# A change to a kernel

A Trainium2 kernel in Tile. Each change is traced through the code before it is run; then its result is given, and at the end why.

## The inputs

From the reference program:

~~~python
D_MODEL = 1024
BATCH = 1
SEQ = 256
DEPTH = 2
BLOCK = 128
NORM_EPS = 1e-6
SWA_WINDOW = 128
SWA_HEADS = 4
SWA_KV_HEADS = 2
SWA_HEAD_DIM = 64
CONV_WIDTH = 256
CONV_K = 3
MLA_HEADS = 4
MLA_Q_RANK = 256
MLA_KV_RANK = 128
MLA_NOPE_DIM = 64
MLA_ROPE_DIM = 32
MLA_V_DIM = 64
ROPE_THETA = 10000.0
SB_HEADS = 4
SB_HEAD_DIM = 64
GROUP_WIDTH = 256
N_GROUPS = 4
D_MIX = GROUP_WIDTH * N_GROUPS
A_Q = SWA_HEADS * SWA_HEAD_DIM
A_KV = SWA_KV_HEADS * SWA_HEAD_DIM
SB_W = SB_HEADS * SB_HEAD_DIM
IN_SIZES = (A_Q, A_KV, A_KV,
            CONV_WIDTH, CONV_WIDTH, CONV_WIDTH,
            MLA_Q_RANK, MLA_KV_RANK, MLA_ROPE_DIM,
            SB_W, SB_W, SB_W,
            D_MIX)
D_IN = int(sum(IN_SIZES))
SPLIT_IDX = [int(v) for v in np.cumsum(IN_SIZES)[:-1]]
N_META = 16
DN_HEADS = 4
DN_DK = 128
DN_DV = 128
DN_KEY = DN_HEADS * DN_DK
DN_VAL = DN_HEADS * DN_DV
CONV_W = 4
CHUNK = 64
SA_HEADS = 8
SA_DH = 64
SA_W = SA_HEADS * SA_DH
IDX_HEADS = 8
IDX_DH = 64
K_MAX = 256
def setup_inputs(seed=0):
    out = dict(first_inputs(seed))
    for name, value in second_inputs(seed + 1).items():
        if name != "x":
            out[name + "_2"] = value
    return out
def setup_inputs(seed=0):
    import zlib
    import numpy as np
    out = dict(_drawn_inputs(seed))
    spreads = {}
    factors = {'attn_sinks': 2.828,
     'conv_b': 4.582,
     'mla_q_norm': 2.947,
     'dn_norm_g_2': 8.0,
     'b_grp_2': 8.0,
     'b_rtr_2': 7.144}
    for name, (base, spread) in spreads.items():
        noise = np.random.default_rng([zlib.crc32(name.encode()), seed]).standard_normal(out[name].shape)
        drawn = base * np.exp(spread * noise) if base else spread * noise
        out[name] = __import__('jax').numpy.asarray(drawn.astype(out[name].dtype))
    for name, factor in factors.items():
        out[name] = (out[name] * factor).astype(out[name].dtype)
    return out
~~~

## The kernel

This version passes the check below. Parts that the changes do not touch are left out, as marked.

~~~python
import numpy as np
import concourse.bass as bass
import concourse.tile as tile
from concourse import mybir
F = mybir.dt.float32
FR = mybir.dt.float32r
BF = mybir.dt.bfloat16
I32 = mybir.dt.int32
AF = mybir.ActivationFunctionType
OP = mybir.AluOpType
AX = mybir.AxisListType
PSUM = bass.MemoryType.PSUM
NEG = -1.0e30
D = 1024
TM1 = 256
CAP = 64
MAIN = 64
EPS = 1e-6
WARM0 = 20
ASIDE = ({0: (0,), 1: (), 2: ()}, {1: (), 2: ()})
EARLY = (0, 0), (0, 1)
RING2 = 12, 13
FIRSTW = 3
PIECE = 512
# ... lines 25 to 27 left out
GORD = (1, 3, 2, 0)
SEQ = (1, "conv", 3, 2, 0)
PAIRS = [*range(0, 16), *range(32, 48), *range(16, 32), *range(48, 64)]
SWAP = [(i + 16) % 32 for i in range(32)]
# ... lines 32 to 43 left out
    same = (j // 64) == (i // 64)
# ... lines 45 to 53 left out
    pair = np.array(PAIRS)[np.arange(128) % 64][None, :]
# ... lines 55 to 66 left out
_C = _consts()
MASKS = ["lt", "causal_neg", "window_neg", "dn_a", "dn_l", "lev1", "lev2", "lev4", "lev8", "lev16", "lev32", "lev1t", "ident"]
FIRST = ["freq", "eps6", "one", "ident"]
# ... lines 70 to 73 left out
NFIRST = sum(_COFF[_k][1] for _k in FIRST)
CONST = np.concatenate([_C[_k] for _k in _COFF], 1)
CMASK = np.concatenate([_C[_k] for _k in MASKS], 1)
# ... lines 77 to 89 left out
TT = ((0, 16), (16, 144), (144, 272))
ALPHA = float((2.0 * 2) ** 0.25)
def _cols(w, idx):
    return w[:, idx].reshape(8, 128, len(idx)).transpose(1, 0, 2).reshape(128, -1)
# ... lines 94 to 172 left out
class K:
    def __init__(self, tc, ins, outs):
        self.tc, self.nc, self.ins, self.outs = tc, tc.nc, ins, outs
        self.flip = 0
        self.ring = 4
    def c(self, name):
        o, n = _COFF[name]
        return self.cst[:, o:o + n]
    def b(self, name):
        o = MASKS.index(name) * 128
        return self.mask[:, o:o + 128]
    def ps(self, tag="ps"):
        return self.pp.tile([128, 512], F, name=tag, tag=tag, bufs=4)
    def sb(self, pool):
        def make(shape, name, dt=F, tag=None, bufs=1):
            n = int(np.prod(shape[1:])) * (2 if dt == BF else 4) * bufs
            self.rec[tag or name] = max(n, self.rec.get(tag or name, 0))
            return pool.tile(shape, dt, name=name, tag=tag or name, bufs=bufs)
        self.rec = {}
        return make
    def evac(self, out, in_, eng=None):
        nc = self.nc
        if eng is None:
            self.flip ^= 1
            eng = "a" if self.flip else "v"
        if eng == "a":
            nc.scalar.copy(out, in_)
        else:
            nc.vector.tensor_copy(out, in_)
    def setup(self, ctx):
        nc, tc = self.nc, self.tc
        self.cp = ctx.enter_context(tc.tile_pool(name="const", bufs=1))
        self.wp = ctx.enter_context(tc.tile_pool(name="wring", bufs=1))
        self.rp = ctx.enter_context(tc.tile_pool(name="resid", bufs=1))
        x = [self.rp.tile([128, 1024], F, name=f"x{t}", tag=f"h{t + 1}") for t in range(2)]
        self.pp = ctx.enter_context(tc.tile_pool(name="psum", bufs=4, space=PSUM))
        self.cst = self.cp.tile([128, CONST.shape[1]], F, name="cst")
        self.pos_i = self.cp.tile([128, 2], I32, name="pos_i")
        self.vec1 = [self.cp.tile([128, V1N], F, name=f"vec1_{l}") for l in range(2)]
        self.vec2 = [self.cp.tile([128, V2N], F, name=f"vec2_{l}") for l in range(2)]
# ... lines 213 to 216 left out
        nc.sync.dma_start(x[1], self.ins["x"][1])
        self.small = self.sb(self.cp)
        self.h0 = self.rp.tile([128, 1024], F, name="h0", tag="h0")
        self.junk = self.cp.tile([128, 512], BF, name="junk")
        self.ident = self.c("ident")
        self.mask = self.cp.tile([128, CMASK.shape[1]], BF, name="mask")
        self.identb, self.causb, self.windb = self.b("ident"), self.b("causal_neg"), self.b("window_neg")
        self.onesb = self.cp.tile([128, 128], BF, name="onesb")
        nc.vector.memset(self.onesb, 1.0)
        self.zerob = self.cp.tile([128, 128], BF, name="zerob")
        nc.vector.memset(self.zerob, 0.0)
        self.mhalf = self.cp.tile([128, 8], F, name="mhalf")
        nc.vector.memset(self.mhalf, -0.5)
        return x
    def warm(self, n):
        p = self.ps().rearrange("p (i c) -> p i c", i=4)
        for i in range(n):
            m = self.nc.tensor.matmul(p, self.zerob, self.zerob[:, None, :].to_broadcast([128, 4, 128]), start=True, stop=True)
            self.tc.keep_in_program_order(m)
    def late(self, raw):
        nc = self.nc
        nc.sync.dma_start(self.cst[:, NFIRST:], self.ins["cst"][:, NFIRST:])
        nc.sync.dma_start(self.vec1[1], self.ins["vec1"][1])
        nc.sync.dma_start(self.h0[:16], self.ins["meta"])
        for l in range(2):
            nc.sync.dma_start(self.vec2[l], self.ins["vec2"][l])
        nc.sync.dma_start(raw, self.ins["cmask"])
        nc.vector.tensor_copy(self.mask, raw)
    def wtile(self, src, cols, k=8):
        w = self.wp.tile([128, 2048], F, name="w", tag="w", bufs=self.ring)
        self.nc.sync.dma_start(w[:, :k * cols], src)
        return w[:, :k * cols].rearrange("p (k c) -> p k c", k=k)
    def wsplit(self, sb, src, cols, k=8, tags=None, aside=0):
        nc = self.nc
        n = k * cols
        w = self.wp.tile([128, 2048], F, name="w", tag="w", bufs=self.ring)
        nc.sync.dma_start(w[:, :n], src)
        if tags:
            hi, lo = (sb([128, 2048], t, FR) for t in tags)
# ... lines 256 to 258 left out
        for a in range(0, n, step):
            b = min(a + step, n)
            nc.scalar.copy(hi[:, a:b], w[:, a:b])
            m = b if aside == 2 else a if aside else a + (b - a) * 3 // 4
            if m > a:
                nc.vector.tensor_sub(lo[:, a:m], w[:, a:m], hi[:, a:m].bitcast(F))
            if m < b:
                nc.gpsimd.tensor_sub(lo[:, m:b], w[:, m:b], hi[:, m:b].bitcast(F))
        v = lambda x: x[:, :n].rearrange("p (k c) -> p k c", k=k)
        return v(hi), v(lo)
    def act_set(self, name):
        return self.tc.keep_in_program_order(self.nc.scalar.preload_act_table_set(name)).ins
    def rsqrt(self, out, in_, scale, eps, mul=1.0):
        nc = self.nc
        nc.scalar.activation(out, in_, AF.Ln, bias=self.c(eps)[:in_.shape[0]], scale=scale)
        nc.scalar.activation(out, out, AF.Exp, scale=-0.5)
    def rope_tables1(self, tmp):
        nc = self.nc
        self.cs1 = self.cp.tile([128, 2, 2, 16], F, name="cs1")
# ... lines 278 to 300 left out
    def block1(self, x):
        with self.tc.tile_pool(name="act1", bufs=1, reuse_waits="tile") as ap:
# ... lines 303 to 320 left out
    def sums1(self, sb, x, t):
        ss = sb([128, 2], "ss", bufs=2)
        for hf in range(2):
            self.nc.scalar.activation(sb([128, 512], "junkx", BF, tag="bc"), x[t][:, hf * 512:(hf + 1) * 512], AF.Square,
                                      accum_out=ss[:, hf:hf + 1])
        return ss
    def rs1(self, sb, ss, n=128, eps=EPS):
        nc = self.nc
        b = sb([128, 1], "rsb", bufs=3)[:n]
        nc.vector.tensor_scalar(b, ss[:n, 0:1], 1.0 / D, eps, op0=OP.mult, op1=OP.add)
        rs = sb([128, 1], "rs", bufs=3)[:n]
        nc.scalar.activation(rs, ss[:n, 1:2], AF.Ln, bias=b, scale=1.0 / D)
        self.rooted = nc.scalar.activation(rs, rs, AF.Exp, scale=-0.5)
        return rs
    def scale1(self, sb, x, t, first=False):
# ... lines 336 to 363 left out
    def layer1(self, l, x, sb):
# ... lines 365 to 368 left out
        V = lambda k, i=0: vec[:, V1OFF[k] + i:V1OFF[k] + i + 1]
# ... lines 370 to 376 left out
        def unit(u):
# ... lines 378 to 389 left out
            return ready[u]
        def fm(u, half, p=None):
            w = unit(u)
            p = self.ps("mm")[:, :256] if p is None else p
            c = slice(half * 128, half * 128 + 128)
            for j, (a, b) in enumerate(((w[0], hh), (w[0], hl), (w[1], hh))):
                for k in range(8):
                    nc.tensor.matmul(p, a[:, k, c], b[:, k], start=j == 0 and k == 0, stop=j == 2 and k == 7)
            return p
        def tm(u, t, n):
            w = unit(u)
            p = self.ps("mm")[:, :n]
            s = slice(t * 128, (t + 1) * 128)
            for j, (a, b) in enumerate(((hh, w[0]), (hl, w[0]), (hh, w[1]))):
                for k in range(8):
                    nc.tensor.matmul(p, a[:, k, s], b[:, k], start=j == 0 and k == 0, stop=j == 2 and k == 7)
            return p
# ... lines 407 to 420 left out
        for i, (u, half) in enumerate(((0, 0), (0, 1), (1, 0))):
# ... lines 422 to 450 left out
        def gate(g):
            p = self.ps("mm")
            for i in range(2):
                fm(9 + g, i, p[:, i * 256:(i + 1) * 256])
                if i:
                    self.silu(sg[:, 2 * g:2 * g + 2].rearrange("p i q -> p (i q)"), p, sb([128, 512], "ge"))
                yield
            here.add(("g", g))
# ... lines 459 to 463 left out
                bc = sb([128, 256], "bc")
# ... lines 465 to 491 left out
        def wait(*names):
            while not all(n in here for n in names):
                yield
# ... lines 495 to 515 left out
        def softmax(t, ps, scale, sinks):
            P = (k4("P1") if t else k2("P0")).rearrange("p (h k) -> p h k", h=4)
# ... lines 518 to 520 left out
            nm = sb([128, 4], "nm", bufs=4)
# ... lines 522 to 566 left out
        def attend():
# ... lines 568 to 603 left out
            for i in range(2):
                H = slice(i, 4, 2)
# ... lines 606 to 642 left out
            for hp in range(2):
                H = slice(2 * hp, 2 * hp + 2)
# ... lines 645 to 672 left out
            def c_terms(h):
                r = slice(64 * (h % 2), 64 * (h % 2) + 64)
                return [(qn[r, h // 2], kn[r, h // 2]), (qr[r, h // 2], kr[r])]
# ... lines 676 to 695 left out
            def a_terms(h):
                r = slice(64 * (h // 2), 64 * (h // 2) + 64)
                return [(aq[r, h % 2], ak[r])]
# ... lines 699 to 706 left out
        def norms():
            for g in GORD:
                yield from wait(g, ("g", g))
                finish(g)
                yield
# ... lines 712 to 718 left out
        gm = self.wp.tile([128, 2048], F, name="gm", tag="w", bufs=self.ring) if l else None
        gpost = gm[:, :1024] if l else sb([128, 1024], "gpost")
        src = self.ins["npost"]
# ... lines 722 to 729 left out
                        acc[t, hf] = self.ps("mm")
# ... lines 731 to 737 left out
        def sums(t, hf, ss):
            p = acc[t, hf]
            nc.scalar.activation(self.junk, p, AF.Square, accum_out=ss[:, hf:hf + 1])
            nc.vector.tensor_mul(mx[t][:, hf * 512:(hf + 1) * 512], p, gpost[:, hf * 512:(hf + 1) * 512])
        def add(t, ss):
            rs = self.rs1(small, ss)
            for hf in range(2):
                c = slice(hf * 512, (hf + 1) * 512)
                nc.vector.scalar_tensor_tensor(x[t][:, c], mx[t][:, c], rs, x[t][:, c], op0=OP.mult, op1=OP.add)
# ... lines 747 to 765 left out
        def post():
            sums(1, 0, ssq[1])
            add(1, ssq[1])
        return post
    def silu(self, out, p, e):
        nc = self.nc
        nc.scalar.activation(e, p, AF.Exp, scale=-1.0)
        nc.scalar.activation(e, e, AF.Ln, bias=self.c("one")[:e.shape[0]])
        nc.scalar.activation(e, e, AF.Exp, scale=-1.0)
        nc.vector.tensor_mul(out, e, p)
    def rpow(self, out, in_, scale, eps):
        nc = self.nc
        n = in_.shape[0]
        nc.gpsimd.tensor_scalar(out, in_, scale, eps, op0=OP.mult, op1=OP.add)
        nc.gpsimd.tensor_tensor(out, out, self.mhalf[:n, :in_.shape[1]], op=OP.pow)
    def rows(self, dst, l, name):
        src = self.ins["rows2"]
        off = src.offset + (l * 4 + ROWS2.index(name)) * 1024
        self.nc.scalar.dma_start(dst, bass.AP(tensor=src.tensor, offset=off, ap=[[0, 128], [512, 2], [1, 512]]))
        return [dst[:, 0], dst[:, 1]]
    def turned(self, h, tiles):
        res = {}
        for t in tiles:
            n = TT[t][1] - TT[t][0]
            for q in range(2):
                p = res[t, q] = self.ps()
                for c in range(4):
                    self.nc.tensor.transpose(p[:, c * 128:c * 128 + n], h[t][:n, (4 * q + c) * 128:(4 * q + c + 1) * 128],
                                             self.ident[:n, :n])
        return res
    def transposed(self, dst, h, tiles, lo=None, eng=None, got=None):
        nc = self.nc
        for (t, q), p in (got or self.turned(h, tiles)).items():
            a, b = TT[t]
            v = p.rearrange("p (c n) -> p c n", c=4)[:, :, :b - a]
            o = dst[:, 4 * q:4 * q + 4, a:b]
            if lo is None:
                self.evac(o, v, eng)
            else:
                nc.scalar.copy(o, v)
                nc.vector.tensor_sub(lo[:, 4 * q:4 * q + 4, a:b], v, o.bitcast(F))
    def spreads(self, u, s, n, between=None):
        nc = self.nc
        nm, q = s[:n, 2:3], s[:, 3:5]
        nc.vector.tensor_scalar(nm, s[:n, 0:1], s[:n, 1:2], -1.0 / D, op0=OP.add, op1=OP.mult)
        for hf in range(2):
            nc.scalar.activation(self.junk[:n], u[hf][:n], AF.Square, bias=nm, accum_out=q[:n, hf:hf + 1])
        if between:
            between(nm)
        return nm, self.rs1(self.small, q, n, 1e-5)
    def layernorm(self, items, g, b):
        nc = self.nc
        todo = []
        def scale(o, v, n, nm, aside):
            for hf in range(2):
                if hf not in aside:
                    nc.vector.scalar_tensor_tensor(o[hf], v[hf], nm, g[hf][:n], op0=OP.add, op1=OP.mult)
        for out, u, s, n, spread, aside in items:
            v, o = [x[:n] for x in u], [out[:n, hf * 512:(hf + 1) * 512] for hf in range(2)]
            nm, rs = spread or self.spreads(u, s, n, lambda nm: scale(o, v, n, nm, aside))
            for hf in aside:
                nb = s[:n, 5:6]
                nc.gpsimd.tensor_mul(nb, nm, rs)
                nc.scalar.activation(v[hf], v[hf], AF.Identity, bias=nb, scale=rs)
                nc.gpsimd.tensor_mul(v[hf], v[hf], g[hf][:n])
                nc.gpsimd.tensor_add(o[hf], v[hf], b[hf][:n])
            todo.append((v, o, n, nm, rs, aside, spread))
        for v, o, n, nm, rs, aside, spread in todo:
            if spread:
                scale(o, v, n, nm, aside)
            for hf in range(2):
                if hf not in aside:
                    self.normed = nc.vector.scalar_tensor_tensor(o[hf], o[hf], rs, b[hf][:n], op0=OP.mult, op1=OP.add)
    def block2(self, l, h):
        from contextlib import ExitStack
        last = l == 1
        with ExitStack() as ctx:
            ap = ctx.enter_context(self.tc.tile_pool(name=f"act2_{l}", bufs=1, reuse_waits="tile"))
            h1 = self.attn2(l, h, ap, last)
        with ExitStack() as ctx:
            ap = ctx.enter_context(self.tc.tile_pool(name=f"moe_{l}", bufs=1, reuse_waits="tile"))
            post = self.moe(l, h1, ap, last)
        post()
        return h1
    def attn2(self, l, h, ap, last):
        nc = self.nc
        sb = self.sb(ap)
        for tag, w, bufs in (("d2", 512, 16), ("d2m", 64, 10), ("s272", 275, 12), ("P", 432, 2), ("PT", 384, 2), ("sv", 1536, 1),
                             ("bias1", 136, 1), ("bias2", 136, 1), ("ki", 272, 1), ("misc", 272, 1), ("sml", 48, 1), ("ex", 36, 1),
                             ("m8", 8, 4), ("whi0", 2048, 1), ("wlo0", 2048, 1), ("hh", 2176, 1),
                             ("yh", 1088, 1), ("oh", 1088, 1), ("ol", 1088, 1), ("qi", 1088, 1), ("whi1", 2048, 1),
                             ("wlo1", 2048, 1), ("hl", 2176, 1), ("zo", 2176, 1), ("skq", 2176, 1), ("qkv", 3264, 1)):
            sb([128, w], tag, bufs=bufs)
        vec = self.vec2[l]
        V = lambda k, i=0, n=1: vec[:, V2OFF[k] + i:V2OFF[k] + i + n]
        self.lg = self.cp.tile([128, 3, 36], F, name="lg", tag="lg", bufs=1)
        if not last:
            nc.gpsimd.memset(self.lg[:, 0], 0.0)
        hh, hl = sb([128, 8, 272], "hh", FR), sb([128, 8, 272], "hl", FR)
        s272 = lambda nm, n=128, w=272: sb([n, w], nm, tag="s272", bufs=12)
        L4 = lambda nm, n=128: sb([128, 4, n], nm, tag="d2" if n == 128 else "d2m", bufs=16 if n == 128 else 10)
        big = lambda nm, tag, dt=F: sb([128, 4, 272], nm, dt, tag=tag)
        secs = ["iq", "dk", "dq", "dv", "dz", "sk", "sq", "sv"]
        units = [("misc", 0)] + [(n, g) for n in ("dk", "dq", "dv", "dz", "iq", "sk", "sq", "sv") for g in range(2)]
        units += [("wo", g) for g in range(4)]
        ready = {}
        def unit(name, g):
            i = units.index((name, g))
            for n, k in units[:min(i + 2, len(units))]:
                if (n, k) not in ready:
                    j = units.index((n, k))
                    if n == "misc":
                        src, cols = self.ins["w2misc"][l], 80
                    elif n == "wo":
                        src, cols = self.ins["w2out"][l, k], 256
                    else:
                        src, cols = self.ins["w2in"][l, 2 * secs.index(n) + k], 256
                    tags = ("hh", "hl") if (n, k) == ("wo", 2) else (f"whi{(j - j // 20) % 2}", f"wlo{(j - j // 20) % 2}")
                    ready[n, k] = self.wsplit(sb, src, cols, tags=tags, aside=EARLY[l][j] if j < 2 else 0)
            return ready[name, g]
        def proj(p, name, i):
            w = unit(name, i // 2)
            c = slice((i % 2) * 128, (i % 2) * 128 + (80 if name == "misc" else 128))
            for j, (a, x) in enumerate(((w[0], hh), (w[0], hl), (w[1], hh))):
                for k in range(8):
                    nc.tensor.matmul(p, a[:, k, c], x[:, k], start=j == 0 and k == 0, stop=j == 2 and k == 7)
        def fm(name, i):
            p = self.ps("mm")[:, :272]
            proj(p, name, i)
            return p
# ... lines 896 to 902 left out
        p = self.ps("mm")
        proj(p[:80, :272], "misc", 0)
        misc = sb([128, 272], "misc")
        gts = s272("gts")
        self.evac(gts[64:80], p[64:80, :272], "v")
        self.evac(misc[:64], p[:64, :272], "v")
# ... lines 909 to 925 left out
        nc.scalar.activation(ga, ga, AF.Exp, scale=-1.0)
# ... lines 927 to 932 left out
        def decays():
            p = self.ps()
            for i, m in enumerate(("tri_in", "blk", "top", "bot")):
                w = self.c(m) if i < 2 else self.c(m).to_broadcast([128, 128])
                if i < 2:
                    nc.tensor.matmul(p[:16, 4 * i:4 * i + 4], w[:16, :16], gg[:16, 0], start=True, stop=True)
                nc.tensor.matmul(p[:, 8 + 8 * i:16 + 8 * i], w, gg[:, 1:3].rearrange("p t h -> p (t h)"), start=True, stop=True)
            nc.vector.tensor_copy(gc[:16, 0].rearrange("p a h -> p (a h)"), p[:16, 0:8])
            nc.vector.tensor_copy(gc[:, 1:3], p[:, 8:24].rearrange("p (a t h) -> p t a h", a=2, t=2))
            nc.scalar.activation(egl, p[:, 24:40].rearrange("p (c t h) -> p t c h", c=2, t=2), AF.Exp)
        wr = sb([128, 8, 36], "wr")
        nc.scalar.dma_start(wr.rearrange("p k c -> p (k c)"), self.ins["wr"][l])
        qkv = sb([128, 12, 272], "qkv")
        late = []
        pss = self.ps()
        def squares(i):
            c = (4, 5, 6, 7, 0, 1, 2, 3)[i]
            sq = s272("sqk")
            nc.scalar.activation(sq, qkv[:, c], AF.Square)
            for t, (a, b) in enumerate(TT):
                nc.tensor.matmul(pss[:b - a, t * 8 + c:t * 8 + c + 1], sq[:, a:b], self.c("one"), start=True, stop=True)
        for n, (name, c0) in enumerate((("dk", 4), ("dq", 0), ("dv", 8))):
            for i in range(4):
# ... lines 956 to 960 left out
                self.evac(x[:, 3:], fm(name, i), "a")
                acc = s272("cacc")
                nc.vector.tensor_scalar(acc, x[:, 3:], V("cw", 4 * c + 3), None, op0=OP.mult)
                for k in range(3):
                    nc.vector.scalar_tensor_tensor(acc, x[:, k:k + 272], V("cw", 4 * c + k), acc, op0=OP.mult, op1=OP.add)
                late.append((c, acc))
                if c == 6:
                    decays()
                    self.act_set("silu_and_others")
                if n or c >= 6:
                    for d, v in late:
                        nc.scalar.activation(qkv[:, d], v, AF.Silu)
                    late.clear()
        zo = sb([128, 8, 272], "zo")
# ... lines 975 to 977 left out
        exps = self.act_set("natural_log_exp_and_others")
        hv = lambda x, n: x.rearrange("p (h c) -> p h c", h=4)[:, :, :n]
        q0 = 16 if last else 0
        nq = 272 - q0
        def delta():
# ... lines 983 to 994 left out
            nc.vector.tensor_sub(nb, lnk, gc[:, :, 0])
            ex = sb([128, 3, 3, 4], "ex")
            nc.scalar.activation(ex[:, :, 0], row[:, 1], AF.Exp)
            nc.vector.tensor_add(ex[:, :, 1], nb, gc[:, :, 1])
            nc.vector.tensor_scalar(ex[:, :, 2], nlb, -1.0, None, op0=OP.mult)
            nc.scalar.activation(ex[:, :, 1:3], ex[:, :, 1:3], AF.Exp)
            nc.vector.tensor_scalar(ex[:, :, 0], ex[:, :, 0], -1.0, None, op0=OP.mult)
            yield
            dn = {}
            def tile_(t):
                a, b = TT[t]
                n = b - a
                l4 = lambda nm, w=n: L4(nm, w)
                bc = lambda m: self.b(m)[:n, None, :n].to_broadcast([n, 4, n])
                pe = []
                for r in range(2):
                    px = self.ps()
                    for hd in range(4):
                        nc.tensor.matmul(px[:, hd * 128:hd * 128 + n], row[:n, r, t, hd:hd + 1].to_broadcast([n, 128]),
                                         self.ident[:n, :n], start=hd == 0, stop=hd == 3)
                    pe.append(px)
                p1, p2 = pe
                E = l4("dE")
                nc.scalar.activation(E[:, :, :n], hv(p1, n), AF.Exp)
                qd = l4("qd")
                nc.gpsimd.tensor_mul(qd[:, :, :n], qkv[:, 0:4, a:b], E[:, :, :n])
                DA, DL = l4("DA"), l4("DL")
                nc.vector.tensor_add(DL[:n, :, :n], hv(p2, n)[:n], bc("dn_l"))
                nc.vector.tensor_add(DA[:n, :, :n], hv(p1, n)[:n], bc("dn_a"))
                for X in (DL, DA):
                    for hd in range(4):
                        nc.scalar.activation(X[:n, hd, :n], X[:n, hd, :n], AF.Exp, bias=nb[:n, t, hd:hd + 1])
                yield
                pk = self.ps()
                for hd in range(4):
                    nc.tensor.matmul(pk[:n, hd * 128:hd * 128 + n], qkv[:, 4 + hd, a:b], qkv[:, 4 + hd, a:b], start=hd == 0, stop=hd == 3)
                AT, LT = DA, DL
                nc.vector.tensor_mul(LT[:n, :, :n], hv(pk, n)[:n], DL[:n, :, :n])
                yield
                pl = self.ps()
                for hd in range(4):
                    nc.tensor.transpose(pl[:n, hd * 128:hd * 128 + n], LT[:n, hd, :n], self.ident[:n, :n])
                X, XT = l4("dX"), l4("dXT")
                nc.vector.tensor_mul(X[:n, :, :n], hv(pl, n)[:n], bc("lev1"))
                nc.vector.tensor_add(X[:n, :, :n], X[:n, :, :n], bc("ident"))
                nc.gpsimd.tensor_mul(XT[:n, :, :n], LT[:n, :, :n], bc("lev1t"))
                nc.gpsimd.tensor_add(XT[:n, :, :n], XT[:n, :, :n], bc("ident"))
                yield
                pq = self.ps()
                for hd in range(4):
                    nc.tensor.matmul(pq[:n, hd * 128:hd * 128 + n], qkv[:, 4 + hd, a:b], qkv[:, hd, a:b], start=hd == 0, stop=hd == 3)
                nc.vector.tensor_mul(AT[:n, :, :n], hv(pq, n)[:n], DA[:n, :, :n])
                top = 32 if t else 8
                s = 2
                while s <= top:
                    pm = self.ps()
                    for hd in range(4):
                        nc.tensor.matmul(pm[:n, hd * 128:hd * 128 + n], LT[:n, hd, :n], X[:n, hd, :n], start=hd == 0, stop=hd == 3)
                    M = l4("dM")
                    nc.vector.tensor_mul(M[:n, :, :n], hv(pm, n)[:n], bc(f"lev{s}"))
                    yield
                    if s < top:
                        py = self.ps()
                        X2 = l4("dX")
                        for hd in range(4):
                            nc.tensor.matmul(py[:n, hd * 128:hd * 128 + n], XT[:n, hd, :n], M[:n, hd, :n], start=hd == 0, stop=hd == 3)
                        nc.vector.tensor_add(X2[:n, :, :n], hv(py, n)[:n], X[:n, :, :n])
                        X = X2
                    px = self.ps()
                    XT2 = l4("dXT")
                    for hd in range(4):
                        nc.tensor.matmul(px[:n, hd * 128:hd * 128 + n], M[:n, hd, :n], XT[:n, hd, :n], start=hd == 0, stop=hd == 3)
                    nc.vector.tensor_add(XT2[:n, :, :n], hv(px, n)[:n], XT[:n, :, :n])
                    XT = XT2
                    s *= 2
                    yield
                pk2, pv2 = self.ps(), self.ps()
                for hd in range(4):
                    nc.tensor.transpose(pk2[:n, hd * 128:(hd + 1) * 128], qkv[:, 4 + hd, a:b], self.ident)
                for hd in range(4):
                    nc.tensor.transpose(pv2[:n, hd * 128:(hd + 1) * 128], qkv[:, 8 + hd, a:b], self.ident)
                kbe, kd, vb = l4("kbe", 128), l4("kd", 128), l4("vb", 128)
                for hd in range(4):
                    c = slice(hd * 128, (hd + 1) * 128)
                    nc.scalar.activation(kbe[:n, hd], pk2[:n, c], AF.Copy, scale=ex[:n, t, 0, hd:hd + 1])
                    nc.vector.tensor_scalar(kd[:n, hd], pk2[:n, c], ex[:n, t, 1, hd:hd + 1], None, op0=OP.mult)
                    nc.scalar.activation(vb[:n, hd], pv2[:n, c], AF.Copy, scale=ex[:n, t, 2, hd:hd + 1])
                yield
                wT = None
                if t:
                    pw = self.ps()
                    for hd in range(4):
                        nc.tensor.matmul(pw[:, hd * 128:hd * 128 + n], kbe[:n, hd], XT[:n, hd, :n], start=hd == 0, stop=hd == 3)
                    wT = l4("wT")
                    self.evac(wT[:, :, :n], hv(pw, n))
                dn[t] = (qd, AT, XT, vb, kd, wT)
                yield
            live = [tile_(0), tile_(1), tile_(2)]
            while live:
                for g in list(live):
                    try:
                        next(g)
                    except StopIteration:
                        live.remove(g)
                yield
            S = None
            for t, (a, b) in enumerate(TT):
                n = b - a
                qd, AT, XT, vb, kd, wT = dn[t]
                pv, po = self.ps(), self.ps()
                for hd in range(4):
                    nc.tensor.matmul(pv[:n, hd * 128:(hd + 1) * 128], XT[:n, hd, :n], vb[:n, hd], start=hd == 0, stop=t == 0 and hd == 3)
                vn = L4("vn")
                for c in range(2 if t else 1):
                    r = slice(64 * c, 64 * c + 64) if t else slice(0, 16)
                    if t:
                        for hd in range(4):
                            nc.tensor.matmul(pv[r, hd * 128:(hd + 1) * 128], wT[:, hd, r], S[:, hd], start=False, stop=hd == 3)
                    self.evac(vn[r].rearrange("p h d -> p (h d)"), pv[r], "a")
                    if t:
                        for hd in range(4):
                            nc.tensor.matmul(po[:, hd * 128 + 64 * c:hd * 128 + 64 * c + 64], S[:, hd], qd[:, hd, r],
                                             start=c == 0 and hd == 0, stop=False)
                    yield
                    if not (t == 2 and c == 1):
                        pS = self.ps()
                        for hd in range(4):
                            nc.tensor.matmul(pS[:, hd * 128:(hd + 1) * 128], kd[r, hd], vn[r, hd], start=hd == 0, stop=hd == 3)
                        S2 = L4("S")
                        if S is None:
                            self.evac(S2.rearrange("p h d -> p (h d)"), pS)
                        else:
# ... lines 1127 to 1129 left out
                        S = S2
                        yield
                if t or not last:
                    for hd in range(4):
                        nc.tensor.matmul(po[:, hd * 128:hd * 128 + n], vn[:n, hd], AT[:n, hd, :n], start=t == 0 and hd == 0, stop=hd == 3)
                    self.evac(oT[:, :, a:b], hv(po, n))
                yield
            for hd in range(4):
                s2 = s272("so")
                nc.scalar.activation(s2[:, q0:], oT[:, hd, q0:], AF.Square)
                p = self.ps()
# ... lines 1141 to 1150 left out
        def select():
            rcos, rsin = self.c("rcos"), self.c("rsin")
            def rope(dst, p):
                raw = s272("raw")
                self.evac(raw, p, "a")
                t = s272("rt")
                nc.vector.stream_shuffle(t, raw, SWAP)
                nc.vector.tensor_mul(t, t, rsin)
                nc.gpsimd.tensor_mul(raw, raw, rcos)
                nc.vector.tensor_add(dst, raw, t)
# ... lines 1161 to 1177 left out
                    p = self.ps("mm")
# ... lines 1179 to 1190 left out
            skq = sb([128, 8, 272], "skq")
# ... lines 1192 to 1218 left out
            svt = sb([128, 3, 512], "sv")
            sv = [svt[:, t] for t in range(3)]
            for t, (a, b) in enumerate(TT):
                p = self.ps("mm")
# ... lines 1223 to 1230 left out
            OFF = {0: 416, 1: 0, 2: 144}
            Pm = {}
            def probs(hd):
                hp, r = hd // 2, slice(64 * (hd % 2), 64 * (hd % 2) + 64)
                P = sb([128, 432], "P", bufs=2)
# ... lines 1236 to 1241 left out
                    p = self.ps("mm")
# ... lines 1243 to 1256 left out
            P = probs(0)
            for hd in range(8):
# ... lines 1259 to 1264 left out
                pt = self.ps("mm")
# ... lines 1266 to 1268 left out
                if hd % 2:
                    pm = self.ps("mm")
# ... lines 1271 to 1273 left out
                    PM = s272("PM", 32)
                    self.evac(PM[:, q0:], pm[:32, q0:272])
                PT = sb([128, 384], "PT", bufs=2)
# ... lines 1277 to 1288 left out
                P = nxt
# ... lines 1290 to 1306 left out
        def early():
            for t in order:
                acc[0, t] = self.ps()
                yield from out(0, t, (0,))
# ... lines 1311 to 1333 left out
        def logits(t):
            a, b = TT[t]
            self.transposed(hT, h, [t], eng="a")
            yield
            p = self.ps()
            for k in range(8):
                nc.tensor.matmul(p[:b - a, :36], hT[:, k, a:b], wr[:, k], start=k == 0, stop=k == 7)
            nc.vector.tensor_add(self.lg[:b - a, t], p[:b - a, :36], V("brt", 0, 36)[:b - a])
            yield
# ... lines 1343 to 1348 left out
                    acc[hf, t] = self.ps("mm")
# ... lines 1350 to 1364 left out
    def moe(self, l, h, ap, last):
        nc = self.nc
        sb = self.sb(ap)
        tiles = (1, 2) if last else (0, 1, 2)
        T = len(tiles)
# ... lines 1370 to 1372 left out
        def wunit(src, cols, k):
            u = seq[0]
            seq[0] += 1
            u -= FIRSTW
            if u >= 0 and u % (nr + self.ring) < nr:
                w = sb([128, 2048], f"w2r{u % (nr + self.ring)}")
            else:
                w = self.wp.tile([128, 2048], F, name="w", tag="w", bufs=self.ring)
            self.tc.keep_in_program_order(nc.sync.dma_start(w, src))
            return w.rearrange("p (k c) -> p k c", k=k)
# ... lines 1383 to 1399 left out
        S = lambda nm, n=None, dt=F: sb([128, T] + ([n] if n else []), nm, dt)
        wide = lambda x, n: x[:, :, None].to_broadcast([128, T, n])
        def first_max(x, n, m, at, hot):
            nc.vector.tensor_reduce(m, x, axis=AX.X, op=OP.max)
            c = S(f"rcand{n}", n)
            nc.vector.tensor_tensor(c, x, m[:, :, None].to_broadcast([128, T, n]), op=OP.is_equal)
            nc.vector.scalar_tensor_tensor(c, c, -64.0, iota(n), op0=OP.mult, op1=OP.add)
            nc.vector.tensor_reduce(at, c, axis=AX.X, op=OP.min)
            nc.vector.tensor_tensor(hot, c, at[:, :, None].to_broadcast([128, T, n]), op=OP.is_equal)
# ... lines 1409 to 1416 left out
        mk, at = S("rmk", 2), S("rat", 2)
# ... lines 1418 to 1452 left out
        nc.vector.scalar_tensor_tensor(code, wide(ga, 2), 8.0, at, op0=OP.mult, op1=OP.add)
# ... lines 1454 to 1464 left out
        def onehot(g):
            OH = {}
            for t in order:
                n = rows[t]
                OH[t] = sb([n, 4, CAP], f"OH{t}", FR)
                nc.vector.tensor_tensor(OH[t], self.c("i64")[:n, None, :].to_broadcast([n, 4, CAP]),
                                        rkm[t][:n, 4 * g:4 * g + 4, None].to_broadcast([n, 4, CAP]), op=OP.is_equal)
            return OH
# ... lines 1473 to 1479 left out
        R = sb([128, 4, 272], "rowsR")
        def spread():
            for r in range(4):
                p = self.ps()
                for j, t in enumerate(tiles):
                    a, b = TT[t]
                    n = b - a
                    src = (code if r < 2 else gate)[:n, j, r % 2:r % 2 + 1]
                    nc.tensor.matmul(p[:, a:b], src.to_broadcast([n, 128]), self.ident[:n, :n], start=j == 0, stop=j == T - 1)
                self.evac(R[:, r, q0:], p[:, q0:272])
# ... lines 1490 to 1515 left out
        def load13(i):
            return [[wunit(self.ins["w13"][l, 2 * i + s, :, q * 2048:(q + 1) * 2048], 512, 4) for q in range(2)]
                    for s in range(2)]
        def load2(i):
            return [wunit(self.ins["w2e"][l, 2 * i + s], 1024, 2) for s in range(2)]
        for g in range(8):
            OH = onehot(g) if g else OH0
# ... lines 1523 to 1534 left out
                ph = self.ps("mm")
# ... lines 1536 to 1555 left out
            def turn(hid):
                p = self.ps()
                for f in range(2):
                    nc.tensor.transpose(p[:, f * 128:(f + 1) * 128], hid[:, f * 128:(f + 1) * 128], self.ident)
                hidT = sb([128, 2, 128], "hidT", bufs=2)
                self.evac(hidT.rearrange("p f c -> p (f c)"), p[:, :256], "a")
                return hidT
# ... lines 1563 to 1568 left out
                    p = self.ps("mm")
# ... lines 1570 to 1586 left out
            if g == 7:
                gb = self.wp.tile([128, 2, 1024], F, name="gb", tag="w", bufs=self.ring)
# ... lines 1589 to 1597 left out
        def post():
            self.layernorm([(acc[t], halves(acc[t]), sums[t], TT[t][1] - TT[t][0], spread2[t], ASIDE[l][t]) for t in order],
                           halves(gb[:, 0]), halves(gb[:, 1]))
        return post
    def count(self, sb, lengths):
        nc = self.nc
        mxc = sb([128, 1], "mxc")
        nc.vector.tensor_reduce(mxc, lengths, axis=AX.X, op=OP.max)
        self.rounds = (272 - MAIN + CAP - 1) // CAP
        cmp = sb([128, 5], "cmp")
        for r in range(self.rounds):
            nc.vector.tensor_scalar(cmp[:, r:r + 1], mxc, float(MAIN + CAP * r), None, op0=OP.is_gt)
        nr = sb([128, 1], "nr")
        nc.vector.tensor_reduce(nr, cmp[:, :self.rounds], axis=AX.X, op=OP.add)
        self.nri = sb([128, 1], "nri", I32)
        nc.vector.tensor_copy(self.nri, nr)
    def overflow(self, l, tiles, sb, rkm, rows, R, part, acc, q0, sums):
# ... lines 1615 to 1620 left out
        with tc.For_i(0, nrv, 1):
            nc.vector.tensor_scalar(base, base, float(CAP), None, op0=OP.add)
            nc.vector.memset(ef, -1.0)
            with tc.For_i(0, 32, 1) as e:
                w13 = []
                for q in range(2):
                    w = self.wp.tile([128, 2048], F, name="w", tag="w", bufs=self.ring)
# ... lines 1628 to 1633 left out
                OH = {}
# ... lines 1635 to 1661 left out
                ph = self.ps("mm")
# ... lines 1663 to 1665 left out
                w = self.wp.tile([128, 2048], F, name="w", tag="w", bufs=self.ring)
# ... lines 1667 to 1676 left out
                    p = self.ps("mm")
# ... lines 1678 to 1705 left out
def kernel(**inputs):
    import concourse.bacc as bacc
    from concourse.bass_utils import run_bass_kernel_spmd
    arrays = {**host1(inputs), **host2(inputs)}
    nc = bacc.Bacc("TRN2", target_bir_lowering=False, num_devices=1, dynamic_dma_scratch_size=1024)
    ins = {n: nc.dram_tensor(n, a.shape, mybir.dt.from_np(a.dtype), kind="ExternalInput").ap() for n, a in arrays.items()}
    out = nc.dram_tensor("out", (2, 128, D), F, kind="ExternalOutput").ap()
    with tile.TileContext(nc) as tc:
        program(tc, ins, out)
    r = run_bass_kernel_spmd(nc, [arrays], core_ids=[0])
    return r.results[0]["out"].reshape(1, 256, D)
~~~

## The check

Each version is built for the chip and then run in the instruction-level simulator with its race detector on. The run must end, and the outputs must be finite and agree with the reference within bounds. A version can fail by a data race, a semaphore race, a deadlock, NaN or inf, wrong values, a read of memory that it has not written, or a refusal by the build. The simulator fills memory that was never written with NaN and refuses most reads of bytes that still belong to an earlier tile. Tile gives a tile its slot at its first write; tiles of one tag take their slots in the order in which the code first writes them, while other ready work may be reordered; a deadlock over slots is found when the kernel is built.

## Change 1, to the kernel above

~~~diff
--- before.py
+++ after.py
@@ -221,6 +221,8 @@
         self.ident = self.c("ident")
         self.mask = self.cp.tile([128, CMASK.shape[1]], BF, name="mask")
         self.identb, self.causb, self.windb = self.b("ident"), self.b("causal_neg"), self.b("window_neg")
+        self.diag = self.cp.tile([128, 8, 64], BF, name="diag")
+        self.icomp = self.cp.tile([128, 64], F, name="icomp")
         self.onesb = self.cp.tile([128, 128], BF, name="onesb")
         nc.vector.memset(self.onesb, 1.0)
         self.zerob = self.cp.tile([128, 128], BF, name="zerob")
@@ -242,6 +244,9 @@
             nc.sync.dma_start(self.vec2[l], self.ins["vec2"][l])
         nc.sync.dma_start(raw, self.ins["cmask"])
         nc.vector.tensor_copy(self.mask, raw)
+        m = self.mask.rearrange("p (m c) -> p m c", c=128)[:, MASKS.index("lev1"):]
+        nc.gpsimd.tensor_add(self.diag, m[:, :, :64], m[:, :, 64:])
+        nc.gpsimd.tensor_add(self.icomp, self.ident[:, :64], self.ident[:, 64:])
     def wtile(self, src, cols, k=8):
         w = self.wp.tile([128, 2048], F, name="w", tag="w", bufs=self.ring)
         self.nc.sync.dma_start(w[:, :k * cols], src)
@@ -850,7 +855,7 @@
     def attn2(self, l, h, ap, last):
         nc = self.nc
         sb = self.sb(ap)
-        for tag, w, bufs in (("d2", 512, 16), ("d2m", 64, 10), ("s272", 275, 12), ("P", 432, 2), ("PT", 384, 2), ("sv", 1536, 1),
+        for tag, w, bufs in (("d2", 512, 11), ("d4", 1024, 3), ("d2m", 64, 10), ("s272", 275, 12), ("P", 432, 2), ("PT", 384, 2), ("sv", 1536, 1),
                              ("bias1", 136, 1), ("bias2", 136, 1), ("ki", 272, 1), ("misc", 272, 1), ("sml", 48, 1), ("ex", 36, 1),
                              ("m8", 8, 4), ("whi0", 2048, 1), ("wlo0", 2048, 1), ("hh", 2176, 1),
                              ("yh", 1088, 1), ("oh", 1088, 1), ("ol", 1088, 1), ("qi", 1088, 1), ("whi1", 2048, 1),
@@ -863,7 +868,7 @@
             nc.gpsimd.memset(self.lg[:, 0], 0.0)
         hh, hl = sb([128, 8, 272], "hh", FR), sb([128, 8, 272], "hl", FR)
         s272 = lambda nm, n=128, w=272: sb([n, w], nm, tag="s272", bufs=12)
-        L4 = lambda nm, n=128: sb([128, 4, n], nm, tag="d2" if n == 128 else "d2m", bufs=16 if n == 128 else 10)
+        L4 = lambda nm, n=128: sb([128, 4, n], nm, tag="d2" if n == 128 else "d2m", bufs=11 if n == 128 else 10)
         big = lambda nm, tag, dt=F: sb([128, 4, 272], nm, dt, tag=tag)
         secs = ["iq", "dk", "dq", "dv", "dz", "sk", "sq", "sv"]
         units = [("misc", 0)] + [(n, g) for n in ("dk", "dq", "dv", "dz", "iq", "sk", "sq", "sv") for g in range(2)]
@@ -1001,7 +1006,18 @@
             nc.vector.tensor_scalar(ex[:, :, 0], ex[:, :, 0], -1.0, None, op0=OP.mult)
             yield
             dn = {}
-            def tile_(t):
+            full = lambda nm: sb([128, 2, 4, 128], nm, tag="d4", bufs=3)
+            Lf, Xf, Mf = full("Lf"), full("Xf"), full("Mf")
+            nc.gpsimd.memset(Xf, 0.0)
+            nc.gpsimd.memset(Mf, 0.0)
+            half = lambda nm: sb([128, 2, 4, 64], nm, tag="d2", bufs=11)
+            cm = lambda m: self.diag[:, m, None, :].to_broadcast([128, 8, 64])
+            flat = lambda x: x.rearrange("p t h c -> p (t h) c")
+            ch = [slice(64 * c, 64 * c + 64) for c in range(2)]
+            def spread(dst, src):
+                nc.scalar.copy(flat(dst)[ch[0], :, ch[0]], flat(src)[ch[0]])
+                nc.gpsimd.tensor_copy(flat(dst)[ch[1], :, ch[1]], flat(src)[ch[1]])
+            def front(t):
                 a, b = TT[t]
                 n = b - a
                 l4 = lambda nm, w=n: L4(nm, w)
@@ -1018,7 +1034,7 @@
                 nc.scalar.activation(E[:, :, :n], hv(p1, n), AF.Exp)
                 qd = l4("qd")
                 nc.gpsimd.tensor_mul(qd[:, :, :n], qkv[:, 0:4, a:b], E[:, :, :n])
-                DA, DL = l4("DA"), l4("DL")
+                DA, DL = l4("DA"), Lf[:, t - 1] if t else l4("DL")
                 nc.vector.tensor_add(DL[:n, :, :n], hv(p2, n)[:n], bc("dn_l"))
                 nc.vector.tensor_add(DA[:n, :, :n], hv(p1, n)[:n], bc("dn_a"))
                 for X in (DL, DA):
@@ -1028,9 +1044,19 @@
                 pk = self.ps()
                 for hd in range(4):
                     nc.tensor.matmul(pk[:n, hd * 128:hd * 128 + n], qkv[:, 4 + hd, a:b], qkv[:, 4 + hd, a:b], start=hd == 0, stop=hd == 3)
-                AT, LT = DA, DL
-                nc.vector.tensor_mul(LT[:n, :, :n], hv(pk, n)[:n], DL[:n, :, :n])
-                yield
+                nc.vector.tensor_mul(DL[:n, :, :n], hv(pk, n)[:n], DL[:n, :, :n])
+                yield
+                pq = self.ps()
+                for hd in range(4):
+                    nc.tensor.matmul(pq[:n, hd * 128:hd * 128 + n], qkv[:, 4 + hd, a:b], qkv[:, hd, a:b], start=hd == 0, stop=hd == 3)
+                nc.vector.tensor_mul(DA[:n, :, :n], hv(pq, n)[:n], DA[:n, :, :n])
+                dn[t] = [qd, DA, DL]
+                yield
+            def inverse0():
+                n = 16
+                l4 = lambda nm: L4(nm, n)
+                bc = lambda m: self.b(m)[:n, None, :n].to_broadcast([n, 4, n])
+                LT = dn[0][2]
                 pl = self.ps()
                 for hd in range(4):
                     nc.tensor.transpose(pl[:n, hd * 128:hd * 128 + n], LT[:n, hd, :n], self.ident[:n, :n])
@@ -1040,20 +1066,15 @@
                 nc.gpsimd.tensor_mul(XT[:n, :, :n], LT[:n, :, :n], bc("lev1t"))
                 nc.gpsimd.tensor_add(XT[:n, :, :n], XT[:n, :, :n], bc("ident"))
                 yield
-                pq = self.ps()
-                for hd in range(4):
-                    nc.tensor.matmul(pq[:n, hd * 128:hd * 128 + n], qkv[:, 4 + hd, a:b], qkv[:, hd, a:b], start=hd == 0, stop=hd == 3)
-                nc.vector.tensor_mul(AT[:n, :, :n], hv(pq, n)[:n], DA[:n, :, :n])
-                top = 32 if t else 8
                 s = 2
-                while s <= top:
+                while s <= 8:
                     pm = self.ps()
                     for hd in range(4):
                         nc.tensor.matmul(pm[:n, hd * 128:hd * 128 + n], LT[:n, hd, :n], X[:n, hd, :n], start=hd == 0, stop=hd == 3)
                     M = l4("dM")
                     nc.vector.tensor_mul(M[:n, :, :n], hv(pm, n)[:n], bc(f"lev{s}"))
                     yield
-                    if s < top:
+                    if s < 8:
                         py = self.ps()
                         X2 = l4("dX")
                         for hd in range(4):
@@ -1068,15 +1089,61 @@
                     XT = XT2
                     s *= 2
                     yield
+                dn[0].append(XT)
+            def inverse():
+                def products(a, b):
+                    p = self.ps()
+                    for i in range(8):
+                        nc.tensor.matmul(p[:, i * 64:i * 64 + 64], flat(a)[:, i], b if b is ic else flat(b)[:, i],
+                                         start=i == 0, stop=i == 7)
+                    return p.rearrange("p (i c) -> p i c", i=8)
+                ic = self.icomp
+                pl = products(Lf, ic)
+                X, XT = half("dX"), half("dXT")
+                nc.vector.tensor_mul(flat(X), pl, cm(0))
+                nc.vector.tensor_add(flat(X), flat(X), cm(7))
+                for r in ch:
+                    nc.gpsimd.tensor_mul(flat(XT)[r], flat(Lf)[r, :, r], self.diag[r, 6, None, :].to_broadcast([64, 8, 64]))
+                nc.gpsimd.tensor_add(flat(XT), flat(XT), cm(7))
+                spread(Xf, XT)
+                yield
+                for lev in range(1, 6):
+                    pm = products(Lf, X)
+                    M = half("dM")
+                    nc.vector.tensor_mul(flat(M), pm, cm(lev))
+                    spread(Mf, M)
+                    yield
+                    if lev < 5:
+                        py = products(Xf, M)
+                        X2 = half("dX")
+                        nc.vector.tensor_add(flat(X2), py, flat(X))
+                        X = X2
+                        yield
+                    px = products(Mf, XT)
+                    XT2 = half("dXT")
+                    nc.vector.tensor_add(flat(XT2), px, flat(XT))
+                    XT = XT2
+                    spread(Xf, XT)
+                    yield
+                for t in (1, 2):
+                    dn[t].append(Xf[:, t - 1])
+                pair.update(vb=full("vb"), wT=full("wT"))
+            def back(t):
+                a, b = TT[t]
+                n = b - a
+                qd, AT, _, XT = dn[t]
+                l4 = lambda nm, w=n: L4(nm, w)
                 pk2, pv2 = self.ps(), self.ps()
                 for hd in range(4):
                     nc.tensor.transpose(pk2[:n, hd * 128:(hd + 1) * 128], qkv[:, 4 + hd, a:b], self.ident)
                 for hd in range(4):
                     nc.tensor.transpose(pv2[:n, hd * 128:(hd + 1) * 128], qkv[:, 8 + hd, a:b], self.ident)
-                kbe, kd, vb = l4("kbe", 128), l4("kd", 128), l4("vb", 128)
+                kd = l4("kd", 128)
+                kbe, vb = (l4("kbe"), pair["vb"][:, t - 1]) if t else (None, l4("vb", 128))
                 for hd in range(4):
                     c = slice(hd * 128, (hd + 1) * 128)
-                    nc.scalar.activation(kbe[:n, hd], pk2[:n, c], AF.Copy, scale=ex[:n, t, 0, hd:hd + 1])
+                    if t:
+                        nc.scalar.activation(kbe[:n, hd], pk2[:n, c], AF.Copy, scale=ex[:n, t, 0, hd:hd + 1])
                     nc.vector.tensor_scalar(kd[:n, hd], pk2[:n, c], ex[:n, t, 1, hd:hd + 1], None, op0=OP.mult)
                     nc.scalar.activation(vb[:n, hd], pv2[:n, c], AF.Copy, scale=ex[:n, t, 2, hd:hd + 1])
                 yield
@@ -1085,18 +1152,19 @@
                     pw = self.ps()
                     for hd in range(4):
                         nc.tensor.matmul(pw[:, hd * 128:hd * 128 + n], kbe[:n, hd], XT[:n, hd, :n], start=hd == 0, stop=hd == 3)
-                    wT = l4("wT")
+                    wT = pair["wT"][:, t - 1]
                     self.evac(wT[:, :, :n], hv(pw, n))
                 dn[t] = (qd, AT, XT, vb, kd, wT)
                 yield
-            live = [tile_(0), tile_(1), tile_(2)]
-            while live:
-                for g in list(live):
-                    try:
-                        next(g)
-                    except StopIteration:
-                        live.remove(g)
-                yield
+            pair = {}
+            for live in ([front(0), front(1), front(2)], [inverse0(), inverse()], [back(0), back(1), back(2)]):
+                while live:
+                    for g in list(live):
+                        try:
+                            next(g)
+                        except StopIteration:
+                            live.remove(g)
+                    yield
             S = None
             for t, (a, b) in enumerate(TT):
                 n = b - a
~~~

### Trace

1. The hunks in order.
 - `setup`: `diag` [128,8,64] BF (1024 B per partition) and `icomp` [128,64] F (256 B) join the const pool.
 - `late`: two GpSimd adds fill them from `mask` and `ident`.
 - `attn2`: tag "d2" falls from 16 to 11 slots of 2048 B. A new tag "d4" has 3 slots of 4096 B. `L4` follows.
 - `delta`: `Lf`, `Xf`, `Mf` come on "d4", with memsets of the last two, and `half` tiles on "d2". `tile_` becomes `front`, `inverse0`, `inverse` and `back`. Tiles 1 and 2 share one inverse; `vb` and `wT` for t=1,2 also move to "d4".

2. Who fills `diag` and `icomp`? `MASKS.index("lev1")` is 5 of 13 names, so the slice has 8 entries: lev1, lev2, lev4, lev8, lev16, lev32, lev1t, ident. That matches `diag`'s 8. `cm(0)` is lev1, `cm(lev)` for 1..5 is lev2..lev32, index 6 is lev1t, index 7 is ident. The mask is written by `nc.vector.tensor_copy(self.mask, raw)` one line earlier, and Tile derives the cross-engine wait. All operands are in SBUF, so GpSimd may touch them. `ident` belongs to FIRST and is in use from layer 1.

3. Algebra of the compact form. `icomp[p,c]` is 1 where p mod 64 equals c. `products(Lf, ic)` gives row m, column c: Lf[c,m] + Lf[64+c,m]. When Lf is block diagonal in 64-chunks, only the row of m's own chunk is nonzero, so the result is the compact transpose. Block diagonality rests on "dn_l". Its definition lies in `_consts`, left out; the printed part only shows `same = (j // 64) == (i // 64)` there. The analogous attention term adds `AT` over all 128 rows on top of a per-chunk state, which needs chunk masking in "dn_a". No printed line contradicts the same masking in "dn_l".

4. The levels. Old: M = lev·(LTᵀX), X += XTᵀM, XT += MᵀXT. New, lev=1: `products(Lf, X)`, mask lev2, `spread(Mf, M)`; `products(Xf, M)` uses the full form of the current XT, because `spread(Xf, XT)` ran before the loop; `products(Mf, XT)` then uses the compact XT. A block-diagonal stationary operand times a compact moving operand gives each chunk's own product. Middle trip lev=3 repeats it with lev8. Last trip lev=5 (lev32) skips X2, as the old `s < top` did. The final `spread(Xf, XT)` leaves the full XT for `back`. The values agree with the old recurrence.

5. Could an unwritten byte enter? `Xf` and `Mf` are zeroed whole before `spread`, which writes only [0:64, :, 0:64] and [64:128, :, 64:128]. `Lf` gets both t halves from `front(1)` and `front(2)` with n = 128, so all 128×128 per head. Initial `XT` is written for both chunk row ranges by the `for r in ch` loop before `cm(7)` is added. `vb` and `wT` halves are written whole by `back(1)` and `back(2)`, each read after its own write. Nothing here reads NaN.

6. PSUM: `products` writes eight [128,64] outputs, 8·64 = 512 fp32, one bank. Only i=0 has start. The Trainium skill's PSUM page says first_mm clears the bits of the whole bank in the written quadrants, and later matmuls without it overwrite where the bit is clear. Columns are disjoint, so all eight land as overwrites.

7. Slots of "d4". First writes in code order are Xf, Mf (memsets), Lf, then `vb`, `wT`. Does `wT` need the slot of `Xf`, which `pw` and later `pv` still read? Slots come from the free pool, not from fixed rotation. Lf's last read is lev 5's `pm`, Mf's is lev 5's `px`; both precede `back`. So `vb` and `wT` take those two and Xf stays live until the state loop. Three slots suffice, with no cycle.

8. Slots of "d2", now 11. After `front`: qd1, DA1, qd2, DA2 are live (E1 and E2 end with qd). In a level, X, XT, M, X2 make 8; XT2 comes when the old X is done, with 9 as a safe bound. In `back`: kd0, vb0, kbe1, kd1, kbe2, kd2 plus the four make 10. State loop t=0: kd0, vb0, kd1, kd2, the four, vn, S make 10. At t=1: kd1, kd2, the four, vn, S, S2 make 9. Lines 1127 to 1129 are left out, but a slot remains even then. "d2m" holds only tile 0's 16-wide tiles: about eight live at once under 10.

9. Do the names and unpackings hold? `dn[t] = [qd, DA, DL]`; `inverse0` appends XT for 0 and `inverse` appends for 1 and 2, so `qd, AT, _, XT = dn[t]` finds four. `pair` is assigned before the generators start. `pair.update(...)` runs at the end of `inverse`, and the phases are sequential, so `back` sees it. `kbe` is None only for t=0, where the `if t` guard skips it. `front` keeps `bc` and `hv`. `ic` is bound before the first `products` call.

10. PSUM tiles of tag "ps": each product bank is consumed by a Vector op before the next product. `back` takes two banks in one step and reads them in that step, against four slots. The interleaving with `select` shifts by a few yields; `select` prints only "mm" banks, and its remaining lines are left out.

11. Engine rules. `spread` reads and writes the same partitions on both engines: ScalarE 0..63, GpSimd 64..127. No GpSimd op touches PSUM; `pl`, `pm`, `py`, `px` go through Vector with one PSUM input each. Vector's SBUF pairs all start at partition 0, so the different-quadrant hang does not arise. Broadcast shapes [128,8,64] and [64,8,64] match their partners. `scalar.copy` is in every activation set, so the table choice does not matter.

12. Space. "d2" plus "d4" is 22528 + 12288 = 34816 B against 32768 B: 2048 more, and 1280 B more in const, 3328 B in all. Listed attention tags, with `wr`, come to 166,176 B, the residual 12,288 B and the ring 32,768 B: 211,232 B. Of the 229,376 B per partition, 18,144 B remain before the scratch (set to 1024) and the const pool. The const widths are left out, as is the MoE ring's total, so the margin cannot be closed exactly.

13. Weighing. No certain fault was found. The riskiest new access is `wT` taking a "d4" slot while `Xf` is still read; it closes because the last `products(Lf, X)` and `products(Mf, XT)` precede `pair.update(...)`, leaving two free slots. Remaining doubt lies in unseen space totals and the unseen "dn_l" mask. The forecast is a pass.

Verdict before the run: it passes the check (chance of passing: 81 in 100).

### Result

The version passed the check.

## Why change 1 passed

A near version deadlocked:

~~~text
DeadlockException: Deadlock detected!
Tile gb_5875 (needed by I-5876, InstDMACopy from kernel.py::789) is waiting for a slot of tag 'skq' of pool 'act2_0' (bufs=1); all of that tag's slots are held by skq_4712.
Tile vn_4987 (needed by I-4988, InstTensorCopy from kernel.py::199) is waiting for a slot of tag 'd2' of pool 'act2_0' (bufs=11); all of that tag's slots are held by DA_4207, DA_4232, kd_4820, kd_4845, kd_4870, qd_4205, qd_4230, vb_4846, vb_4871, wT_4934, wT_4941.
[cut]
~~~

From that version to this one:

~~~diff
--- before.py
+++ after.py
@@ -1128,4 +1128,5 @@
                 for t in (1, 2):
                     dn[t].append(Xf[:, t - 1])
+                pair.update(vb=full("vb"), wT=full("wT"))
             def back(t):
                 a, b = TT[t]
@@ -1138,8 +1139,10 @@
                 for hd in range(4):
                     nc.tensor.transpose(pv2[:n, hd * 128:(hd + 1) * 128], qkv[:, 8 + hd, a:b], self.ident)
-                kbe, kd, vb = l4("kbe", 128), l4("kd", 128), l4("vb", 128)
+                kd = l4("kd", 128)
+                kbe, vb = (l4("kbe"), pair["vb"][:, t - 1]) if t else (None, l4("vb", 128))
                 for hd in range(4):
                     c = slice(hd * 128, (hd + 1) * 128)
-                    nc.scalar.activation(kbe[:n, hd], pk2[:n, c], AF.Copy, scale=ex[:n, t, 0, hd:hd + 1])
+                    if t:
+                        nc.scalar.activation(kbe[:n, hd], pk2[:n, c], AF.Copy, scale=ex[:n, t, 0, hd:hd + 1])
                     nc.vector.tensor_scalar(kd[:n, hd], pk2[:n, c], ex[:n, t, 1, hd:hd + 1], None, op0=OP.mult)
                     nc.scalar.activation(vb[:n, hd], pv2[:n, c], AF.Copy, scale=ex[:n, t, 2, hd:hd + 1])
@@ -1150,8 +1153,9 @@
                     for hd in range(4):
                         nc.tensor.matmul(pw[:, hd * 128:hd * 128 + n], kbe[:n, hd], XT[:n, hd, :n], start=hd == 0, stop=hd == 3)
-                    wT = l4("wT")
+                    wT = pair["wT"][:, t - 1]
                     self.evac(wT[:, :, :n], hv(pw, n))
                 dn[t] = (qd, AT, XT, vb, kd, wT)
                 yield
+            pair = {}
             for live in ([front(0), front(1), front(2)], [inverse0(), inverse()], [back(0), back(1), back(2)]):
                 while live:
~~~

The most likely break was slot supply. The change cuts tag "d2" from 16 to 11 slots, while the results of all three tiles wait for the state loop together, as they did before the change.

The near version's message shows the limit. All 11 "d2" slots are held by two `qd`, two `DA`, three `kd`, two `vb` and two `wT` when `vn` asks for one. That `vn` is likely the first of the state loop, since all three `kd` are live. `kd` for t=0 is read only by the `pS` matmuls, which need `vn`; the others are read later still. No slot can come free. The `gb` wait on "skq" is likely a consequence.

`pair.update(vb=full("vb"), wT=full("wT"))` moves those four tiles to "d4". Seven holders remain, so `vn` and `S` fit, even with `vb` of t=0 counted. `kbe` is skipped for t=0, and the peak in `back` is at most 10.

On "d4", `Lf` and `Mf` are last read at `lev` 5, before `back`, while `Xf` stays live. Two freed slots meet two new tiles. The deciding rule, that a first write waits while all of its tag's slots are held, comes from the message and the check's text.

On a chip. No chip run of this version is shown, and a pass in the simulator leaves that open.

The trace in hindsight. The forecast was right. Steps 7 and 8 decided it. Recounted, "d4" needs three slots of three. "d2" needs at most 10 of 11 in `back`, 10 in the state loop at t=0 and 9 at t=1 by the printed lines. The space sum recounts too: 166,176 + 12,288 + 32,768 = 211,232 B, leaving 18,144 B.

Step 3 rested on the left-out "dn_l" mask: the compact products sum over both chunks, so they need it block diagonal, and the agreement with the reference supports that for these inputs. Step 12 rested on left-out const widths; the build settles that space suffices. Steps 8 and 10 left unseen lines open; the completed build shows no slot deadlock there.

To carry over. When a change cuts a tag's slots and several tiles finish one phase together, count the tiles still to be read at the next phase's first new tile, and check that one slot is free without that tile's own consumers having run.
